# A change to a kernel

A Trainium2 kernel in Tile. Each change is traced through the code before it is run; then its result is given, and at the end why.

## The inputs

From the reference program:

~~~python
D_MODEL = 1024
BATCH = 1
SEQ = 512
DEPTH = 1
N_META = 16
EPS = 1e-6
D_FF = 2816
MLA_HEADS = 8
MLA_Q_RANK = 256
MLA_KV_RANK = 128
MLA_NOPE = 64
MLA_ROPE = 32
MLA_V = 64
ROPE_THETA = 10000.0
Q_BLOCK = 128
GDN_HEADS = 8
GDN_DK = 64
GDN_DV = 64
CONV_K = 4
CHUNK = 64
SPLITS = (MLA_Q_RANK, MLA_KV_RANK, MLA_ROPE,
          GDN_HEADS * GDN_DK, GDN_HEADS * GDN_DK, GDN_HEADS * GDN_DV,
          GDN_HEADS, GDN_HEADS, GDN_HEADS * GDN_DV,
          D_MODEL, D_MODEL)
D_IN = sum(SPLITS)
GDN_CONV_CH = 2 * GDN_HEADS * GDN_DK + GDN_HEADS * GDN_DV
HEAD_DIM = 64
D_MIX = D_MODEL
A_HEADS = D_MIX // 2 // HEAD_DIM
A_KV = A_HEADS // 4
B_HEADS = D_MIX // 2 // HEAD_DIM
B_KV = B_HEADS // 4
D_A = A_HEADS * HEAD_DIM
D_B = B_HEADS * HEAD_DIM
KV_A = A_KV * HEAD_DIM
KV_B = B_KV * HEAD_DIM
N_HEADS_TOTAL = A_HEADS + B_HEADS
SWA_WINDOW = 128
ATTN_BLOCK = 128
CMP_LEN = 32
CMP_STRIDE = 16
CMP_HIDDEN = 256
SEL_LEN = 64
SEL_TOPK = 16
NSA_WINDOW = 512
NSA_Q_CHUNK = 32
def setup_inputs(seed=0):
    out = dict(first_inputs(seed))
    for name, value in second_inputs(seed + 1).items():
        if name != "x":
            out[name + "_2"] = value
    return out
def setup_inputs(seed=0):
    import zlib
    import numpy as np
    out = dict(_drawn_inputs(seed))
    spreads = {}
    factors = {'ffn1_norm': 5.821,
     'mix_norm': 4.563,
     'q_norm': 8.0,
     'kv_norm': 8.0,
     'gdn_norm': 7.908,
     'ffn2_norm': 7.483,
     'final_norm': 2.902,
     'b_ada_2': 8.0,
     'norm_gain_2': 5.818,
     'b_nsa_gate_2': 8.0,
     'q_gain_a_2': 8.0,
     'k_gain_a_2': 8.0,
     'sinks_2': 49.783,
     'q_gain_b_2': 8.0,
     'k_gain_cmp_2': 8.0,
     'k_gain_sel_2': 8.0,
     'k_gain_win_2': 8.0,
     'cmp_pos_k_2': 8.0,
     'cmp_pos_v_2': 3.282,
     'w_cmp_k1_2': 5.766,
     'w_cmp_k2_2': 5.322,
     'rel_bias_2': 4.322}
    for name, (base, spread) in spreads.items():
        noise = np.random.default_rng([zlib.crc32(name.encode()), seed]).standard_normal(out[name].shape)
        drawn = base * np.exp(spread * noise) if base else spread * noise
        out[name] = __import__('jax').numpy.asarray(drawn.astype(out[name].dtype))
    for name, factor in factors.items():
        out[name] = (out[name] * factor).astype(out[name].dtype)
    return out
~~~

## The kernel

This version passes the check below. Parts that the changes do not touch are left out, as marked.

~~~python
import math
from contextlib import ExitStack
from itertools import chain
import numpy as np
import concourse.bass as bass
import concourse.tile as tile
from concourse import mybir
F32 = mybir.dt.float32
F32R = mybir.dt.float32r
U8 = mybir.dt.uint8
AF = mybir.ActivationFunctionType
ALU = mybir.AluOpType
AX = mybir.AxisListType
PSUM = bass.MemoryType.PSUM
DRAM = bass.MemoryType.DRAM
NM = 16
S = 512
NT = S + NM
D = 1024
KD = 8
FF = 2816
KF = FF // 128
HF = KF // 2
EPS = 1e-6
BIG = 1e30
XB = [(NM + 128 * i, 128) for i in range(4)]
MB = (0, NM)
HALVES = [(0, 264), (264, 264)]
FULL = [(0, 512)]
BA_C, Q_C, K_C, V_C, CQ_C, CKV_C, Z_C, GM_C, GG_C = "ba", "q", "k", "v", "cq", "ckv", "z", "gm", "gg"
WIN_ORDER = ["k0", "k1", "k2", "k3", "q0", "q1", "q2", "q3", "v0", "v1", "v2", "v3", "cq0", "cq1", "ckv", "ba",
             "z0", "z1", "z2", "z3"] + [f"gm{i}" for i in range(8)] + [f"gg{i}" for i in range(8)]
def _cols(w, m):
    k = w.shape[0] // 128
    n = w.shape[1] // 128
    return np.ascontiguousarray(w.reshape(k, 128, n, 128).transpose(2, 1, 0, 3))
def _vec(v):
    return np.ascontiguousarray(v.reshape(-1, 128).T)
class Pack:
    def __init__(self):
        self.parts, self.at, self.n = [], {}, 0
    def add(self, name, a):
        a = np.asarray(a, np.float32).reshape(128, -1)
        self.at[name] = (self.n, a.shape[1])
        self.parts.append(a)
        self.n += a.shape[1]
    def get(self):
        return np.ascontiguousarray(np.concatenate(self.parts, 1))
def _t5_bucket(n):
    n = np.maximum(n, 0)
    nf = np.maximum(n, 1).astype(np.float32)
    large = 16 + (np.log(nf / np.float32(16)) / np.float32(math.log(8.0)) * np.float32(16)).astype(np.int32)
    return np.where(n < 16, n, np.minimum(large, 31))
# ... lines 54 to 169 left out
def weave(main, side=(), rate=1.0):
    side, due = iter(side), 0.0
    for _ in main:
        due += rate
        while due >= 1:
            next(side, None)
            due -= 1
    for _ in side:
        pass
def body(tc, A, out, VAT, CAT, tap=lambda name, ap: None):
    nc = tc.nc
    V, SC, G, T, SY = nc.vector, nc.scalar, nc.gpsimd, nc.tensor, nc.sync
    es = ExitStack()
    def pool(name, bufs=1, side="left", st=es, **k):
        return st.enter_context(tc.tile_pool(name=name, bufs=bufs, side=side, **k))
    def scope():
        st = ExitStack()
        es.callback(st.close)
        return st
    const = pool("const")
    psum = pool("psum", 1, space=PSUM)
# ... lines 191 to 194 left out
    def col(t, at, n, j=None):
        o, w = at[n]
        return t[:, o:o + w] if j is None else t[:, o + j:o + j + 1]
    cst = const.tile([128, A["cst0"].shape[1]], F32, name="cst")
    vec = const.tile([128, A["vec"].shape[1]], F32, name="vec")
    C = lambda n: col(cst, CAT, n)
    W = lambda n, j=None: col(vec, VAT, n, j)
# ... lines 202 to 204 left out
    hT = hp.tile([128, KD, NT], F32, name="hT")
    SY.dma_start(out=vec, in_=A["vec"])
    turn = {}
    ALL = "01234567"
    def bank(group=ALL):
        i = turn.get(group, 0)
        turn[group] = i + 1
        b = group[i % len(group)]
        return psum.tile([128, 512], F32, tag="b" + b, name="b" + b)
    feed, fed = [], []
    def split_weights(src, shape):
        n = int(np.prod(shape[1:]))
        raw = wp.tile([128, 1024], F32, tag="wraw", name="wraw", bufs=4)
        hi = wp.tile([128, 1024], F32R, tag="whi", name="whi", bufs=2)
        lo = wp.tile([128, 1024], F32R, tag="wlo", name="wlo", bufs=2)
# ... lines 220 to 227 left out
    AHEAD = 1
    def prefetch(n):
        while feed and len(fed) < n:
            fed.append(split_weights(*feed.pop(0)))
    def next_w():
        prefetch(AHEAD + 1)
        return fed.pop(0)
    def feed_block(src, K, step=8):
        for o in range(0, K, step):
            n = min(step, K - o)
            feed.append((src[:, o:o + n], (128, n, 128)))
    def split_x(hi, lo, src, scale=None):
        if scale is None:
            SC.activation(hi, src, AF.Copy)
            V.tensor_sub(lo, src, hi.bitcast(F32))
        else:
            SC.activation(hi, src, AF.Copy, scale=scale)
            V.scalar_tensor_tensor(lo, src, scale, hi.bitcast(F32), op0=ALU.mult, op1=ALU.subtract)
    def mm3(ps, wh, wl, xh, xl, start, stop):
        T.matmul(ps, lhsT=wh, rhs=xh, start=start, stop=False)
        T.matmul(ps, lhsT=wh, rhs=xl, start=False, stop=False)
        T.matmul(ps, lhsT=wl, rhs=xh, start=False, stop=stop)
    def mm_steps(banks, K, xh, xl, halves):
        k = 0
        while k < K:
            wh, wl = next_w()
            n = wh.shape[1]
            for kk in range(n):
                c = k + kk
                for b, (o, m) in zip(banks, halves):
                    T.matmul(b[:, :m], lhsT=wh[:, kk], rhs=xh[:, c, o:o + m], start=c == 0, stop=False)
                for b, (o, m) in zip(banks, halves):
                    T.matmul(b[:, :m], lhsT=wh[:, kk], rhs=xl[:, c, o:o + m], start=False, stop=False)
                for b, (o, m) in zip(banks, halves):
                    T.matmul(b[:, :m], lhsT=wl[:, kk], rhs=xh[:, c, o:o + m], start=False, stop=c == K - 1)
                if kk % 2:
                    yield
            k += n
    def mm_block(*args):
        for _ in mm_steps(*args):
            pass
    def rpow(dst, src):
        G.tensor_tensor(out=dst, in0=src, in1=C("mhalf")[0:src.shape[0], 0:src.shape[1]], op=ALU.pow)
    def token_rsqrt(acc, blocks, nfeat, name, grp=ALL):
        p = bank(grp)
        for j, (o, n) in enumerate(blocks):
            T.matmul(p[:n, j:j + 1], lhsT=acc[:, o:o + n], rhs=ones[:, 0:1], start=True, stop=True)
        nb = len(blocks)
        v = sm.tile([128, 8], F32, tag="tv", name="tv")
        r = sm.tile([128, 8], F32, tag=name, name=name, bufs=1)
        if nb > 4:
            V.memset(v[:, 4:5], 1.0)
            V.tensor_scalar(v[:NM, 4:5], p[:NM, 4:5], 1.0 / nfeat, EPS, op0=ALU.mult, op1=ALU.add)
        V.tensor_scalar(v[:, 0:4], p[:, 0:4], 1.0 / nfeat, EPS, op0=ALU.mult, op1=ALU.add)
        rpow(r[:, :nb], v[:, :nb])
        return r
    def rows(dst, r, meta, grp=ALL):
        dg = sm.tile([128, 4, 128], F32, tag="diag", name="diag", bufs=1)
        V.tensor_tensor(out=dg, in0=ident.unsqueeze(1).to_broadcast([128, 4, 128]),
                        in1=r[:, 0:4].unsqueeze(2).to_broadcast([128, 4, 128]), op=ALU.mult)
        p = bank(grp)
        T.matmul(p, lhsT=ones, rhs=dg.rearrange("p a b -> p (a b)"), start=True, stop=True)
        o = NM if meta else 0
        SC.activation(dst[:, o:o + S], p, AF.Copy)
        if meta:
            d2 = sm.tile([NM, NM], F32, tag="diag2", name="diag2", bufs=1)
            V.tensor_scalar(d2, ident[:NM, :NM], r[:NM, 4:5], None, op0=ALU.mult)
            p2 = bank(grp)
            T.matmul(p2[:, :NM], lhsT=ones[:NM, :], rhs=d2, start=True, stop=True)
            SC.activation(dst[:, 0:NM], p2[:, :NM], AF.Copy)
    def add_square(acc, src, first, tp):
        if first:
            SC.activation(acc, src, AF.Square)
        else:
            q = tp.tile([128, src.shape[1]], F32, tag="sq", name="sq", bufs=2)
            SC.activation(q, src, AF.Square)
            V.tensor_add(acc, acc, q)
    def feed_ffn(n):
        for hf in range(2):
            for m in range(HF):
                for q in range(2):
                    feed_block(A["wgu" + n][hf * HF + m, q], KD, 8 if feed else 4)
            for m in range(KD):
                feed_block(A["wdn" + n][m, :, hf * HF:(hf + 1) * HF], HF)
    feed_ffn("1")
    for i in range(len(WIN_ORDER)):
        feed_block(A["win"][i], KD)
    def ffn(h, n_tok, o0, halves, R, xh, xl, scales, done, step=None):
        with ExitStack() as st:
            gp = pool("ffn_g", st=st)
            tp = pool("ffn_t", 2, st=st)
            gh = gp.tile([128, HF, n_tok], F32R, name="gh")
            gl = gp.tile([128, HF, n_tok], F32R, name="gl")
            for hf in range(2):
                for m in range(HF):
                    pg = [bank() for _ in halves]
                    mm_block(pg, KD, xh, xl, halves)
                    pu = [bank() for _ in halves]
                    mm_block(pu, KD, xh, xl, halves)
                    if hf == m == 0:
                        scales()
                    g = tp.tile([128, n_tok], F32, tag="g", name="g")
                    u = tp.tile([128, n_tok], F32, tag="u", name="u")
                    t = tp.tile([128, n_tok], F32, tag="t", name="t")
                    for b, (o, w) in zip(pg, halves):
                        V.tensor_mul(g[:, o:o + w], b[:, :w], R[:, o:o + w])
                    SC.activation(t, g, AF.Tanh, scale=0.5)
                    for b, (o, w) in zip(pu, halves):
                        V.tensor_mul(u[:, o:o + w], b[:, :w], R[:, o:o + w])
                    V.scalar_tensor_tensor(g, t, 1.0, g, op0=ALU.add, op1=ALU.mult)
                    V.tensor_mul(u, u, g)
                    split_x(gh[:, m], gl[:, m], u)
                    if step:
                        step()
                for m in range(KD):
                    pd = [bank() for _ in halves]
                    mm_block(pd, HF, gh, gl, halves)
                    for b, (o, w) in zip(pd, halves):
                        hs = h[:, m, o0 + o:o0 + o + w]
                        V.scalar_tensor_tensor(hs, b[:, :w], 0.25, hs, op0=ALU.mult, op1=ALU.add)
                    if hf == 1:
                        done(m, tp)
    R = big.tile([128, NT], F32, name="R")
    accq = big.tile([128, NT], F32, name="accq")
    xst = scope()
    xp = pool("xg", side="right", st=xst)
    xh = xp.tile([128, KD, NT], F32R, name="xh")
    xl = xp.tile([128, KD, NT], F32R, name="xl")
    warm = sm.tile([128, 8], F32, tag="tv", name="warm")
    V.memset(warm, 0.0)
    SC.activation(warm, warm, AF.Tanh)
    for k0, n in ((0, 1), (1, 1), (2, 2), (4, 2), (6, 2)):
        SY.dma_start(out=hT[:, k0:k0 + n], in_=A["xT"][:, k0:k0 + n])
        if k0 in (0, 2):
            prefetch(1 + k0 // 2)
        for k in range(k0, k0 + n):
            split_x(xh[:, k], xl[:, k], hT[:, k], W("ffn1_norm", k))
    SY.dma_start(out=cst, in_=A["cst0"])
    def scales1():
        for k in range(KD):
            add_square(accq, hT[:, k], k == 0, sm)
        rows(R, token_rsqrt(accq, XB + [MB], D, "r1"), True)
    def next1(m, tp):
        add_square(accq, hT[:, m], m == 0, tp)
    ffn(hT, NT, 0, HALVES, R, xh, xl, scales1, next1)
    R2 = big.tile([128, NT], F32, name="R2")
    hD = dram.tile([128, KD, S], F32, name="hD")
    for m in range(KD):
        split_x(xh[:, m], xl[:, m], hT[:, m], W("mix_norm", m))
        SY.dma_start(out=hD[:, m], in_=hT[:, m, NM:])
    tap("h1", hT)
    if tap("stop1", None):
        return es.close()
    hst.close()
    bD = dram.tile([16, 128 * 384], F32, name="bD")
    def distances():
        with ExitStack() as st:
            tp = pool("bias", 1, side="right", st=st)
            c5 = tp.tile([128, A["cst3"].shape[1]], F32, name="c5")
            SY.dma_start(out=c5, in_=A["cst3"])
            rel = tp.tile([32, 16], F32, name="rel")
            SC.dma_start(out=rel, in_=A["rel"])
            bv = tp.tile([16, 768], F32, name="bv")
            for a in range(2):
                p = bank()
                T.matmul(p[:16, 0:384], lhsT=rel, rhs=col(c5, CAT, "t5")[:32, a * 384:a * 384 + 384], start=True, stop=True)
                V.tensor_add(bv[:, a * 384:a * 384 + 384], p[:16, 0:384], col(c5, CAT, "t5m")[:16, a * 384:a * 384 + 384])
            for a in range(2):
                SC.dma_start(out=bD[8 * a:8 * a + 8].rearrange("h (r c) -> h r c", r=128),
                             in_=bv[8 * a:8 * a + 8, a * 384:a * 384 + 384].unsqueeze(1).to_broadcast([8, 128, 384]))
    feed.append((A["wmv"], (128, 512)))
    for hp in range(4):
# ... lines 400 to 408 left out
    zs = kp.tile([128, 4, S], F32, name="zs")
    og = kp.tile([128, 4, S], F32, name="og")
    thD = dram.tile([128, 16, S], F32, name="thD")
    kp = pool("keep", st=mst)
    qh = kp.tile([128, 2, S], F32R, name="qh")
    ql = kp.tile([128, 2, S], F32R, name="ql")
    ch = kp.tile([128, NT], F32R, name="ch")
    cl = kp.tile([128, NT], F32R, name="cl")
    krope = kp.tile([128, NT], F32, name="krope")
    cm = kp.tile([128, A["cst2"].shape[1]], F32, name="cm")
    SY.dma_start(out=cm, in_=A["cst2"])
    CM = lambda n: col(cm, CAT, n)
    s2p = pool("s2", st=s2st)
    s2 = s2p.tile([128, 12, NT], F32, name="s2")
    msk = s2p.tile([128, 7, 2, 128], U8, name="msk")
    ba = s2p.tile([16, NT], F32, name="ba")
    gtp = pool("gate_t", 2, side="right", st=ost)
    cq = gtp.tile([128, 2, S], F32, name="cq", bufs=1)
    ckv = gtp.tile([128, NT], F32, name="ckv", bufs=1)
    def win(name, banks, tp, cin):
        key = name.rstrip("0123456789")
        j = int(name[len(key):] or 0)
        halves = HALVES if key in ("q", "k", "v", "ba", "ckv") else [(NM, S)]
        pp = [bank(banks) for _ in halves]
        yield from mm_steps(pp, KD, xh, xl, halves)
        if name == WIN_ORDER[0]:
            rows(R2, token_rsqrt(accq, XB + [MB], D, "r2"), True)
        if name == WIN_ORDER[1]:
            distances()
        if key in ("q", "k", "v"):
            i = {"q": 0, "k": 4, "v": 8}[key] + j
            for p, (o, w) in zip(pp, HALVES):
                V.tensor_mul(cin[:, 3 + o:3 + o + w], p[:, :w], R2[:, o:o + w])
            y = tp.tile([128, NT], F32, tag="cy", name="cy")
# ... lines 443 to 445 left out
            t = tp.tile([128, NT], F32, tag="ct", name="ct")
            SC.activation(t, y, AF.Tanh, scale=0.5)
            V.scalar_tensor_tensor(s2[:, i], t, 1.0, y, op0=ALU.add, op1=ALU.mult)
        elif key == "ba":
            for p, (o, w) in zip(pp, HALVES):
                V.tensor_mul(ba[:, o:o + w], p[0:16, :w], R2[0:16, o:o + w])
                V.tensor_mul(krope[64:128, o:o + w], p[64:128, :w], R2[64:128, o:o + w])
        elif key == "ckv":
            for p, (o, w) in zip(pp, HALVES):
                V.tensor_mul(ckv[:, o:o + w], p[:, :w], R2[:, o:o + w])
        elif key == "cq":
            V.tensor_mul(cq[:, j], pp[0], R2[:, NM:])
        elif key == "z":
            zr = gtp.tile([128, S], F32, tag="gr", name="zr", bufs=3)
            V.tensor_mul(zr, pp[0], R2[:, NM:])
            t = gtp.tile([128, S], F32, tag="gt", name="zt")
            SC.activation(t, zr, AF.Tanh, scale=0.5)
            V.scalar_tensor_tensor(zs[:, j], t, 1.0, zr, op0=ALU.add, op1=ALU.mult)
            G.tensor_scalar(zs[:, j], zs[:, j], W("gdn_norm", 0), 0.5, op0=ALU.mult, op1=ALU.mult)
        else:
            gr = gtp.tile([128, S], F32, tag="gr", name="gr", bufs=3)
            V.tensor_mul(gr, pp[0], R2[:, NM:])
            SC.activation(gr, gr, AF.Tanh, scale=0.5)
            SY.dma_start(out=thD[:, j + (8 if key == "gg" else 0)], in_=gr)
    N_FIRST = 16
    with ExitStack() as st:
        tp = pool("conv_t", 2, side="right", st=st)
        cins = [tp.tile([128, NT + 3], F32, name=f"cin{i}", bufs=1) for i in range(3)]
        for c in cins:
            V.memset(c[:, 0:3], 0.0)
        for lv in range(7):
            mf = gtp.tile([128, 2, 128], F32, tag="gt", name="mf")
# ... lines 478 to 486 left out
    def latent():
        grp = bk["side"]
        aq = sm.tile([128, NT], F32, tag="sq", name="aq", bufs=2)
        SC.activation(aq[:, :S], cq[:, 0], AF.Square)
        aq2 = sm.tile([128, NT], F32, tag="sq", name="aq2", bufs=2)
        SC.activation(aq2[:, :S], cq[:, 1], AF.Square)
        V.tensor_add(aq[:, :S], aq[:, :S], aq2[:, :S])
        yield
        rq = token_rsqrt(aq, [(128 * i, 128) for i in range(4)], 256, "rq", grp)
        akv = sm.tile([128, NT], F32, tag="sq", name="akv", bufs=2)
        SC.activation(akv, ckv, AF.Square)
        yield
        rkv = token_rsqrt(akv, XB + [MB], 128, "rkv", grp)
        V.tensor_mul(krope[64:128], krope[64:128], CM("tabk")[64:128])
        kr = gtp.tile([128, NT], F32, tag="gt", name="kr")
# ... lines 502 to 505 left out
        rw = gtp.tile([128, NT], F32, tag="gr", name="rw", bufs=3)
        rows(rw, rq, False, grp)
        yield
        for k in range(2):
            V.tensor_mul(cq[:, k], cq[:, k], rw[:, :S])
            split_x(qh[:, k], ql[:, k], cq[:, k], W("q_norm", k))
        yield
        rw = gtp.tile([128, NT], F32, tag="gr", name="rw2", bufs=3)
        rows(rw, rkv, True, grp)
        yield
        V.tensor_mul(ckv, ckv, rw)
        split_x(ch, cl, ckv, W("kv_norm", 0))
        yield
    gp = pool("gdn", st=s2st)
    tpa = pool("gdn_a", 1, st=s2st)
    pools = {False: tpa}
    cg = gp.tile([128, A["cst1"].shape[1]], F32, name="cg")
    SY.dma_start(out=cg, in_=A["cst1"])
    CG = lambda n: col(cg, CAT, n)
    beta = gp.tile([128, 5, 8], F32, name="beta")
    sa = gp.tile([128, 5, 8], F32, name="sa")
    e1 = gp.tile([128, 5, 8], F32, name="e1")
    e2 = gp.tile([128, 5, 8], F32, name="e2")
    se = gp.tile([128, 5, 8], F32, name="se")
    ea = gp.tile([128, 8], F32, name="ea")
    gg = gp.tile([128, 5, 8], F32, name="gg")
    gs = gp.tile([128, 128], F32, name="gs")
    ge = gp.tile([128, 128], F32, name="ge")
    egl = gp.tile([128, 4, 4], F32, name="egl")
    be = gp.tile([128, 5, 8], F32, name="be")
    nb = gp.tile([128, 5, 8], F32, name="nb")
    hbeta = gp.tile([128, 5, 8], F32, name="hbeta")
# ... lines 538 to 540 left out
    def rates():
        p = bank(bk["side"])
        V.memset(p[:, 0:80], 0.0)
        for j, (o, n) in enumerate(XB + [MB]):
            T.transpose(p[:n, j * 16:j * 16 + 16], ba[:, o:o + n], ident[:16, :16])
        pv = v3(p[:, 0:80], 5)
        SC.activation(beta, pv[:, :, 0:8], AF.Tanh, scale=0.5)
        V.tensor_scalar(beta, beta, 0.5, 0.5, op0=ALU.mult, op1=ALU.add)
        V.tensor_tensor(out=sa, in0=pv[:, :, 8:16], in1=bc4(W("dt_bias"), 5), op=ALU.add)
        yield
        SC.activation(e1, sa, AF.Abs)
        SC.activation(e1, e1, AF.Exp, scale=-1.0)
        V.tensor_scalar(e2, e1, 2.0, None, op0=ALU.add)
        V.reciprocal(e2, e2)
# ... lines 555 to 564 left out
        V.tensor_scalar(sa, sa, 0.0, None, op0=ALU.max)
        V.scalar_tensor_tensor(sa, se, 2.0, sa, op0=ALU.mult, op1=ALU.add)
# ... lines 567 to 579 left out
        yield
        gl = ge[:, 64:96].rearrange("p (b j r) -> p b j r", b=4, r=2)
        for r in range(2):
            V.tensor_copy(egl[64 * r:64 * r + 64], gl[64 * r:64 * r + 64, :, :, r])
        for b in range(5):
            V.tensor_mul(be[:, b], beta[:, b], eg(b))
        V.tensor_scalar(nb, beta, -1.0, None, op0=ALU.mult)
        V.tensor_scalar(hbeta, beta, 0.5, None, op0=ALU.mult)
# ... lines 588 to 590 left out
    TREE = ("NTt", "Tm", "U", "AT", "dt", "p1s", "on", "us", "wT")
    def tl(nm, bufs=1, meta=False):
        if meta:
            return tpa.tile([NM, 4 * NM], F32, tag=nm + "m", name=nm, bufs=bufs)
        return pools[nm in TREE].tile([128, 512], F32, tag=nm, name=nm, bufs=bufs)
    lvb = lambda q, i: bank(bk["tree"][q][i % len(bk["tree"][q])])
    def chunk_inputs(b, d):
        o, n = (XB + [MB])[b]
        meta = b == 4
        mul = lambda dst, src, f: V.tensor_tensor(out=v3(dst[:n], 8), in0=v3(src[:n], 8), in1=hb(f), op=ALU.mult)
        mulg = lambda dst, src, f: G.tensor_tensor(out=v3(dst[:n], 8), in0=v3(src[:n], 8), in1=hb(f), op=ALU.mult)
        ss = tpa.tile([128, 24], F32, tag="ss", name="ss", bufs=2)
        rs = tpa.tile([128, 24], F32, tag="rs", name="rs", bufs=2)
# ... lines 604 to 648 left out
        for nm, src, bufs in todo:
# ... lines 650 to 701 left out
    def tree(b, d):
# ... lines 703 to 707 left out
        for lv in range(1, levels):
# ... lines 709 to 725 left out
            for q in range(2):
                U, Tm, t = d["U"][q], d["T"][q], p1s[q]
                if last and n == 128:
                    pu = lvb(q, lv % 2)
                    for i in range(4):
                        T.matmul(pu[0:64, i * 64:i * 64 + 64], lhsT=t[64:128, i * 64:i * 64 + 64],
                                 rhs=U[64:128, i * 128 + 64:i * 128 + 128], start=True, stop=True)
                    V.tensor_copy(v3(U, 4)[0:64, :, 64:128], v3(pu[0:64, 0:256], 4))
                    yield
                    continue
                if not last:
# ... lines 737 to 739 left out
                    V.copy_predicated(v3(Tm[:n, :w], 4), mk(lv, 0), v3(pt[:n, :w], 4))
                pu = lvb(q, lv % 2)
                for i in range(4):
                    T.matmul(sl(pu, i), lhsT=sl(t, i), rhs=sl(U, i), start=True, stop=True)
                V.copy_predicated(v3(U[:n, :w], 4), mk(lv, 1), v3(pu[:n, :w], 4))
                yield
    state = [None]
    def scan(b, d):
        n = NM if b == 4 else 128
        pu = bank(bk["side"])
        for h in range(8):
            T.matmul(pu[:n, h * 64:h * 64 + 64], lhsT=d["U"][h % 2][:n, (h // 2) * n:(h // 2) * n + n],
                     rhs=d["vb"][:n, h * 64:h * 64 + 64], start=True, stop=True)
        vn = tl("vn", 2)
        us = tl("us") if b < 4 else vn
        SC.activation(us[:n], pu[:n], AF.Copy)
        yield
        old = state[0]
# ... lines 758 to 772 left out
        if b != 3:
# ... lines 774 to 777 left out
            new = tpa.tile([128, 4, 64], F32, tag="St", name="St", bufs=2)
# ... lines 779 to 787 left out
        ss = tpa.tile([128, 24], F32, tag="ss", name="sso", bufs=2)
        rs = tpa.tile([128, 24], F32, tag="rs", name="rso", bufs=2)
        sq = tl("sqt")
        ot = tl("on")
        for q in range(2):
            r = slice(64 * q, 64 * q + 64)
            po = bank(bk["side"])
            for j in range(4):
                c = slice(j * 64, j * 64 + 64)
                h = 2 * j + q
                T.matmul(po[:, c], lhsT=d["qeT"][r, j, :], rhs=old[r, j, :], start=True, stop=False)
                T.matmul(po[:, c], lhsT=d["AT"][q][:, j * 128:j * 128 + 128], rhs=vn[:, h * 64:h * 64 + 64], start=False, stop=True)
            SC.activation(par_(ot, q), v3(po[:, 0:256], 4), AF.Copy)
            yield
# ... lines 802 to 805 left out
        V.tensor_tensor(out=v3(ot, 8), in0=v3(ot, 8), in1=hb(rs[:, 0:8]), op=ALU.mult)
# ... lines 807 to 810 left out
        V.tensor_tensor(out=og[:, :, b * 128:b * 128 + 128], in0=v3(p, 4), in1=zs[:, :, b * 128:b * 128 + 128], op=ALU.mult)
        yield
    D_ = {b: {} for b in (4, 0, 1, 2, 3)}
# ... lines 814 to 835 left out
    QB, SB, TB, OB = "01", "234", "56", "7"
# ... lines 837 to 839 left out
    Vt = mp.tile([128, 5, 512], F32, name="Vt")
    NK = 4
    Kh = [tq.tile([128, NT], F32R, name=f"Kh{i}", bufs=1) for i in range(NK)]
    Kl = [tq.tile([128, NT], F32R, name=f"Kl{i}", bufs=1) for i in range(NK)]
    split_x(Kh[0][64:128], Kl[0][64:128], krope[64:128])
    for i in range(1, NK):
        for t in (Kh, Kl):
            G.tensor_scalar(t[i][64:128], t[0][64:128].bitcast(F32), 1.0, 0.0, op0=ALU.mult, op1=ALU.add)
    wvh, wvl = next_w()
    for j, (o, n) in enumerate(XB + [MB]):
        p = bank(ALL)
        mm3(p[:n], ch[:, o:o + n], cl[:, o:o + n], wvh, wvl, True, True)
        (V.tensor_copy if j % 2 else SC.copy)(Vt[:n, j], p[:n])
    wm, Q = [None], {}
    def project(h):
# ... lines 855 to 862 left out
        q = tq.tile([128, S], F32, tag="q", name="q")
        V.scalar_tensor_tensor(q, p, -(96.0 ** -0.5), CM("tabk")[:, NM:], op0=ALU.mult, op1=ALU.mult)
        Q[h] = tq.tile([128, S], F32R, tag="Qh", name="Qh"), tq.tile([128, S], F32R, tag="Ql", name="Ql")
        split_x(*Q[h], q)
        if par == 0:
            for o, w in HALVES:
                p = bank(QB)
                mm3(p[:, :w], wh[:, 512:640], wl[:, 512:640], ch[:, o:o + w], cl[:, o:o + w], True, True)
                for a in range(2):
                    i = (h + a) % NK
                    split_x(Kh[i][0:64, o:o + w], Kl[i][0:64, o:o + w], p[64 * a:64 * a + 64, :w])
    def scores(hp, d):
        d["pn"] = []
        for h in (2 * hp, 2 * hp + 1):
            i3 = h % NK
            Qh, Ql = Q.pop(h)
            pn = mp.tile([128, 4, NT], F32, tag="pn", name="pn", bufs=4)
            d["pn"].append(pn)
            for i in (3, 2, 1, 0):
                nk = NM + 128 * (i + 1)
                parts = [(0, nk)] if nk <= 512 else [(0, 264), (264, 264)]
                mx = sm.tile([128, 4], F32, tag="mx", name="mx", bufs=6)
                for n_, (o, w) in enumerate(parts):
# ... lines 886 to 888 left out
                    V.tensor_tensor_reduce(out=pn[:, i, o:o + w], in0=p[:, :w], in1=CM("causal")[:, NT - nk + o:NT - nk + o + w],
                                           op0=ALU.add, op1=ALU.min, scale=1.0,
                                           scalar=BIG if n_ == 0 else mx[:, 0:1], accum_out=mx[:, n_:n_ + 1])
                last = len(parts) - 1
                SC.activation(pn[:, i, :nk], pn[:, i, :nk], AF.Exp, scale=-1.0, bias=mx[:, last:last + 1], accum_out=mx[:, 2:3])
                V.reciprocal(mx[:, 3:4], mx[:, 2:3])
                G.tensor_scalar(pn[:, i, :nk], pn[:, i, :nk], mx[:, 3:4], 1.0, op0=ALU.mult, op1=ALU.mult)
# ... lines 896 to 899 left out
    def outputs(hp, d):
# ... lines 901 to 904 left out
        for par in range(2):
# ... lines 906 to 908 left out
            t = mp.tile([NM, S], F32, tag=f"M{par}", name="Mt", bufs=1)
            SC.activation(t, pm[:NM], AF.Copy)
            Mt.append(t)
            yield
        late = []
        for js in ((0,), (1,), (2, 3)):
            Pt = []
            for par in range(2):
# ... lines 917 to 922 left out
                t = mp.tile([128, o], F32, tag=f"P{js[0]}{par}", name="Pt", bufs=1)
# ... lines 924 to 928 left out
                yield
                if late and par == 0:
                    late.pop()()
                    yield
            def weighted(js=js, Pt=Pt):
                if js[0] == 0:
                    for par in range(2):
                        T.matmul(po[rs[par]], lhsT=Vt[:NM, 4, vs[par]], rhs=Mt[par], start=True, stop=False)
                o = 0
                for j in js:
                    for par in range(2):
                        T.matmul(po[rs[par], j * 128:], lhsT=Vt[:, j, vs[par]], rhs=Pt[par][:, o:o + S - j * 128], start=False, stop=j == 3)
                    o += S - j * 128
            late.append(weighted)
        late.pop()()
        yield
        SC.activation(om[:, hp], po, AF.Copy)
# ... lines 946 to 955 left out
    ogh, ogl = m1.tile([128, 4, S], F32R, name="ogh"), m1.tile([128, 4, S], F32R, name="ogl")
    yg = m1.tile([128, KD, S], F32, name="yg")
    def merge_gdn():
        for j in range(4):
            split_x(ogh[:, j], ogl[:, j], og[:, j])
        yield
        for m in range(KD):
            SY.dma_start(out=yg[:, m], in_=thD[:, 8 + m])
        for m in range(KD):
            p = bank("01")
            yield from mm_steps([p], 4, ogh, ogl, FULL)
            V.scalar_tensor_tensor(yg[:, m], yg[:, m], 1.0, p, op0=ALU.add, op1=ALU.mult)
# ... lines 968 to 974 left out
    xh = x2p.tile([128, KD, S], F32R, name="xh2")
    xl = x2p.tile([128, KD, S], F32R, name="xl2")
    h2p = pool("h2", side="right", st=h2st)
    h2 = h2p.tile([128, KD, S], F32, name="h2")
    with ExitStack() as st:
        tp = pool("merge", 1, st=st)
        omh, oml = tp.tile([128, 4, S], F32R, name="omh"), tp.tile([128, 4, S], F32R, name="oml")
        mh, ml = tp.tile([128, KD, S], F32R, name="mh"), tp.tile([128, KD, S], F32R, name="ml")
        for j in range(4):
            split_x(omh[:, j], oml[:, j], om[:, j])
        for m in range(KD):
            ta = tp.tile([128, S], F32, tag="ta", name="ta", bufs=2)
            SY.dma_start(out=ta, in_=thD[:, m])
            p = bank()
            mm_block([p], 4, omh, oml, FULL)
            V.scalar_tensor_tensor(ta, ta, 1.0, p, op0=ALU.add, op1=ALU.mult)
            V.tensor_add(ta, ta, yg[:, m])
            split_x(mh[:, m], ml[:, m], ta)
        for m in range(KD):
            SY.dma_start(out=h2[:, m], in_=hD[:, m])
        for m in range(KD):
            p = bank()
            mm_block([p], KD, mh, ml, FULL)
            V.scalar_tensor_tensor(h2[:, m], p, 0.5, h2[:, m], op0=ALU.mult, op1=ALU.add)
            add_square(accq[:, :S], h2[:, m], m == 0, sm)
            split_x(xh[:, m], xl[:, m], h2[:, m], W("ffn2_norm", m))
    m1st.close()
    gst.close()
    XS = [(128 * i, 128) for i in range(4)]
    def scales2():
        rows(R, token_rsqrt(accq, XS, D, "r3"), False)
    tap("h2", h2)
    if tap("stop5", None):
        return es.close()
    ast = scope()
    apl = pool("ada", side="right", st=ast)
    madd = apl.tile([128, 3, 1024], F32, name="madd")
    csil = apl.tile([128, 8], F32, name="csil")
    SC.activation(csil, W("c"), AF.Tanh, scale=0.5)
    V.tensor_scalar(csil, csil, 0.5, 0.5, op0=ALU.mult, op1=ALU.add)
    V.tensor_mul(csil, csil, W("c"))
    ada_todo = [(k, q) for k in range(KD) for q in range(3)]
    def ada_step():
        if not ada_todo:
            return
        k, q = ada_todo.pop(0)
        raw = apl.tile([128, 1024], F32, tag="wada", name="wada", bufs=2)
        SY.dma_start(out=raw, in_=A["wada"][k, :, q * 1024:(q + 1) * 1024])
        if k == 0:
            V.tensor_scalar(madd[:, q], raw, csil[:, 0:1], None, op0=ALU.mult)
        else:
            V.scalar_tensor_tensor(madd[:, q], raw, csil[:, k:k + 1], madd[:, q], op0=ALU.mult, op1=ALU.add)
    accx = accq[:, :S]
    accf = R2[:, :S]
    def next2(m, tp):
        add_square(accx, h2[:, m], m == 0, tp)
        q = tp.tile([128, S], F32, tag="sq", name="sqf", bufs=2)
        SC.activation(q, h2[:, m], AF.Square, scale=W("final_norm", m))
        if m == 0:
            V.tensor_copy(accf, q)
        else:
            V.tensor_add(accf, accf, q)
# ... lines 1037 to 1049 left out
    def step2():
        ada_step()
        if len(ada_todo) > 20:
            ada_step()
# ... lines 1054 to 1058 left out
    mod = bp.tile([128, 24], F32, name="mod")
# ... lines 1060 to 1064 left out
    g2 = bp.tile([128, 8], F32, name="g2")
    V.scalar_tensor_tensor(g2, mod[:, 8:16], 1.0, W("ng2"), op0=ALU.add, op1=ALU.mult)
    V.tensor_mul(g2, g2, W("final_norm"))
    hgate = bp.tile([128, 8], F32, name="hgate")
    V.tensor_scalar(hgate, mod[:, 16:24], 0.5, None, op0=ALU.mult)
    p = bank()
    for j, (o, n) in enumerate(XS):
        T.matmul(p[:, j:j + 1], lhsT=accx[:, o:o + n], rhs=ones[:, 0:1], start=True, stop=True)
        T.matmul(p[:, 4 + j:5 + j], lhsT=accf[:, o:o + n], rhs=ones[:, 0:1], start=True, stop=True)
    ssv = bp.tile([128, 8], F32, name="ssv")
    rf = bp.tile([128, 8], F32, name="rf")
# ... lines 1076 to 1082 left out
    V.tensor_mul(rf[:, 4:8], ssv[:, 4:8], rf[:, 0:4])
    rows(R, rf[:, 4:8], False)
    for m in range(KD):
        a = sm.tile([128, NT], F32, tag="sq", name="hm", bufs=2)[:, :S]
        V.scalar_tensor_tensor(a, h2[:, m], g2[:, m:m + 1], R[:, :S], op0=ALU.mult, op1=ALU.mult)
        SC.activation(xh[:, m], a, AF.Identity, bias=mod[:, m:m + 1])
        V.scalar_tensor_tensor(xl[:, m], a, mod[:, m:m + 1], xh[:, m].bitcast(F32), op0=ALU.add, op1=ALU.subtract)
    rows(R2, rf[:, 0:4], False)
    xD = dram.tile([128, KD, S], F32, name="xD")
    for m in range(KD):
# ... lines 1093 to 1098 left out
    KAh, KAl, KWh, KWl, KSh, KSl = ([bp.tile([128, n], F32R, name=f"{nm}{g}") for g in range(2)] for nm, n in
                                    (("KAh", S), ("KAl", S), ("KWh", S), ("KWl", S), ("KSh", S + 32), ("KSl", S + 32)))
    VT = {nm: bp.tile([128, 4, 128], F32, name=nm) for nm in ("va", "vs", "vw")}
    qan = bp.tile([128, 4, 512], F32, name="qan")
    qbn = bp.tile([128, 4, 512], F32, name="qbn")
    zz = bp.tile([128, 8, S], F32, name="zz")
    GB = bp.tile([128, 4, 24], F32, name="GB")
    VC = [bp.tile([128, 4, 64], F32, name=f"vc{g}") for g in range(2)]
    for t in VC:
        G.memset(t, 0.0)
    qga = bp.tile([128, 2], F32, name="qga")
    V.tensor_scalar(qga[:, 0:1], W("q_gain_a_2", 0), -0.125, None, op0=ALU.mult)
    V.tensor_scalar(qga[:, 1:2], W("q_gain_b_2", 0), -0.125, None, op0=ALU.mult)
    nsink = bp.tile([128, 8], F32, name="nsink")
    V.tensor_scalar(nsink, W("sinks_2"), -1.0, None, op0=ALU.mult)
    PG, TG = "0123", "4567"
    with ExitStack() as st:
        tp = pool("pr_t", 2, st=st)
        def tok_group(n):
            pp = [bank(PG) for _ in range(4)]
            for k2 in range(4):
                wh, wl = next_w()
                for kk in range(2):
                    k = 2 * k2 + kk
                    for tb in range(4):
                        t = slice(tb * 128, tb * 128 + 128)
                        T.matmul(pp[tb][:, :n], lhsT=xh[:, k, t], rhs=wh[:, kk], start=k == 0, stop=False)
                        T.matmul(pp[tb][:, :n], lhsT=xh[:, k, t], rhs=wl[:, kk], start=False, stop=False)
                        T.matmul(pp[tb][:, :n], lhsT=xl[:, k, t], rhs=wh[:, kk], start=False, stop=k == 7)
            return pp
        def head_norm(ps, n):
            sq = tp.tile([128, 512], F32, tag="hsq", name="hsq")
            r = tp.tile([128, 16], F32, tag="hr", name="hr", bufs=4)
            o = 0
            for p in ps:
                w = p.shape[1]
                SC.activation(sq[:, o:o + w], p, AF.Square)
                o += w
            V.reduce_sum(r[:, 0:n], v3(sq[:, :o], n), axis=AX.X)
            V.tensor_scalar(r[:, 0:n], r[:, 0:n], 1.0 / 64, EPS, op0=ALU.mult, op1=ALU.add)
            rpow(r[:, 8:8 + n], r[:, 0:n])
            return r[:, 8:8 + n]
        def key_norm(pp, o, r_of, dst_h, dst_l, off, gain):
            kns = []
            for tb in range(4):
                kn = tp.tile([128, 2, 2, 64], F32, tag="knd", name="knd", bufs=4)
                src = v3(pp[tb][:, o:o + 128], 2).unsqueeze(2).to_broadcast([128, 2, 2, 64])
                V.tensor_tensor(out=kn, in0=src, in1=r_of[tb].unsqueeze(2).unsqueeze(3).to_broadcast([128, 2, 2, 64]), op=ALU.mult)
                kns.append(kn)
            for g in range(2):
                p = bank(TG)
                for tb in range(4):
                    T.transpose(p[:, tb * 128:tb * 128 + 128], kns[tb][:, g].rearrange("p a b -> p (a b)"), ident)
                split_x(dst_h[g][:, off:off + S], dst_l[g][:, off:off + S], p, gain)
        pp = tok_group(512)
        rr = []
# ... lines 1155 to 1174 left out
        key_norm(pp, 0, rr, KWh, KWl, 0, W("k_gain_win_2", 0))
        SC.activation(GB, GB, AF.Tanh, scale=0.5)
        V.tensor_scalar(GB, GB, 0.5, 0.5, op0=ALU.mult, op1=ALU.add)
        V.tensor_scalar(GB[:, 0, 0:24:3], GB[:, 0, 0:24:3], C("rowok"), None, op0=ALU.mult)
        kc2 = []
        for i in range(10):
            p = bank(PG)
            mm_block([p], KD, xh, xl, FULL)
            if i < 2:
                kt = tp.tile([128, S], F32, tag="kt", name="kt")
                SC.activation(kt, p, AF.Copy)
                k2 = tp.tile([128, 2, S], F32, tag="kc2", name="kc2")
# ... lines 1187 to 1191 left out
            else:
                t = tp.tile([128, S], F32, tag="zt", name="zt")
                SC.activation(t, p, AF.Tanh, scale=0.5)
                V.scalar_tensor_tensor(zz[:, i - 2], t, 1.0, p, op0=ALU.add, op1=ALU.mult)
        for ci, nm in enumerate("kv"):
            w2 = tp.tile([128, 2, 64], F32, tag="wc2", name="wc2")
            SC.dma_start(out=w2, in_=A["wc2" + nm])
            fl = tp.tile([128, 16, 2, 32], F32, tag="fl", name="fl", bufs=1)
# ... lines 1200 to 1207 left out
            fh = tp.tile([128, 1024], F32R, tag="fh", name="fh", bufs=1)
            fo = tp.tile([128, 1024], F32R, tag="fo", name="fo", bufs=1)
            split_x(fh, fo, f2)
            p = bank(PG)
            for c4 in range(4):
                wh, wl = next_w()
                for c in range(4):
                    cc = 4 * c4 + c
                    ls = slice(cc * 64, cc * 64 + 64)
                    T.matmul(p[:64, :256], lhsT=fh[:, ls], rhs=wh[:, c], start=cc == 0, stop=False)
                    T.matmul(p[:64, :256], lhsT=fh[:, ls], rhs=wl[:, c], start=False, stop=False)
                    T.matmul(p[:64, :256], lhsT=fo[:, ls], rhs=wh[:, c], start=False, stop=cc == 15)
            hd = tp.tile([64, 256], F32, tag="hd", name="hd")
            SC.activation(hd, p[:64, :256], AF.Tanh, scale=0.5)
            V.scalar_tensor_tensor(hd, hd, 1.0, p[:64, :256], op0=ALU.add, op1=ALU.mult)
            p = bank(TG)
            for c in range(2):
                T.transpose(p[:, c * 64:c * 64 + 64], hd[:, c * 128:c * 128 + 128], ident[:64, :64])
            hT_ = tp.tile([128, 128], F32, tag="hdT", name="hdT")
            SC.activation(hT_, p[:, 0:128], AF.Copy, scale=0.5)
            p = bank(TG)
            for c in range(2):
# ... lines 1230 to 1234 left out
            else:
                sq = tp.tile([64, 64], F32, tag="csq", name="csq")
                r = tp.tile([64, 4], F32, tag="cr", name="cr")
# ... lines 1238 to 1240 left out
                kd = tp.tile([64, 2, 64], F32, tag="kd", name="kd")
# ... lines 1242 to 1245 left out
                for g in range(2):
                    split_x(KSh[g][:, 0:32], KSl[g][:, 0:32], p[:, 32 * g:32 * g + 32], W("k_gain_cmp_2", 0))
    x2st.close()
    tap("qan", qan); tap("qbn", qbn); tap("zz", zz); tap("GB", GB)
# ... lines 1250 to 1254 left out
    yt = yp.tile([128, 8, S], F32, name="yt")
    def skew(h):
        return bD[h, 0:128 * 383].rearrange("(t c) -> t c", t=128)[:, 0:256]
    SG, RG, OG = "0123", "45", "67"
    with ExitStack() as st:
        tp = pool("at_t", 1, st=st)
        rs = [slice(64 * par, 64 * par + 64) for par in range(2)]
        def normalise(pn, i, cols, r, f):
            V.reciprocal(r, r)
            G.tensor_scalar(pn[:, i, cols], pn[:, i, cols], r, f, op0=ALU.mult, op1=ALU.mult)
        def evacuate(par, dst, src):
            if par:
                SC.activation(dst, src, AF.Copy)
            else:
                V.tensor_copy(dst, src)
        def queries(qn, hp):
            p = bank(RG)
            for tb in range(4):
                T.transpose(p[:, tb * 128:tb * 128 + 128], qn[:, tb, hp * 128:hp * 128 + 128], ident)
            return p
        shared = {}
        def queries_a(hp):
            p = queries(qan, hp)
            qh = tp.tile([128, S], F32R, tag="qs", name="qh", bufs=4)
            ql = tp.tile([128, S], F32R, tag="qs", name="ql", bufs=4)
            split_x(qh, ql, p, qga[:, 0:1])
            shared[hp] = qh, ql
        def queries_b(hp):
            p = queries(qbn, hp)
            qs = []
            for par in range(2):
                q = tp.tile([128, S], F32R, tag="qs", name="qs", bufs=4)
                hi, lo = rs[par], rs[1 - par]
                SC.activation(q[hi], p[hi], AF.Copy, scale=qga[hi, 1:2])
                V.scalar_tensor_tensor(q[lo], p[hi], qga[hi, 1:2], q[hi].bitcast(F32), op0=ALU.mult, op1=ALU.subtract)
                qs.append(q)
            shared[4 + hp] = qs
        def scores_a(hp, d):
            g = hp // 2
            ba_ = []
            for par in range(2):
                t = tp.tile([128, 256], F32, tag=f"ba{par}", name="ba_", bufs=2)
# ... lines 1297 to 1300 left out
            for par in range(2):
# ... lines 1302 to 1305 left out
                pn = tp.tile([128, 4, 512], F32, tag="pn", name="pna", bufs=4)
                mx = tp.tile([128, 8], F32, tag="mx", name="mxa", bufs=4)
                d["pn"].append(pn)
                V.tensor_copy(pn[:, :, 256:257], nsink[:, h:h + 1].unsqueeze(1).to_broadcast([128, 4, 1]))
                for i in (3, 2, 1, 0):
# ... lines 1311 to 1316 left out
                    V.tensor_tensor_reduce(out=pn[:, i, c0:256], in0=p[:, c0:256], in1=ba_[par][:, c0:256], op0=ALU.add, op1=ALU.min,
                                           scale=1.0, scalar=nsink[:, h:h + 1], accum_out=mx[:, i:i + 1])
                    SC.activation(pn[:, i, c0:257], pn[:, i, c0:257], AF.Exp, scale=-1.0, bias=mx[:, i:i + 1], accum_out=mx[:, 4 + i:5 + i])
                    normalise(pn, i, slice(c0, 256), mx[:, 4 + i:5 + i], 1.0)
                    yield
        def outputs_a(hp, d):
# ... lines 1323 to 1325 left out
            for part in (pair[:4], pair[4:]):
                Pt = []
                for par in range(2):
# ... lines 1329 to 1332 left out
                    t = tp.tile([128, 512], F32, tag=f"P0{par}", name="Pa", bufs=1)
# ... lines 1334 to 1344 left out
        bias = [tp.tile([128, 512], F32, name=f"bias{i}") for i in range(4)]
# ... lines 1346 to 1348 left out
        def scores_b(hp, br, d):
# ... lines 1350 to 1356 left out
            for par in range(2):
# ... lines 1358 to 1362 left out
                pn = tp.tile([128, 4, 512], F32, tag="pn", name="pnb", bufs=4)
                mx = tp.tile([128, 8, 4], F32, tag="mxb", name="mxb", bufs=4)
                d["pn"].append(pn)
                if br == 0:
                    pc = tp.tile([128, 4, 32], F32, tag="pc", name="pc", bufs=4)
                    d["pc"].append(pc)
                for i in (3, 2, 1, 0):
# ... lines 1370 to 1372 left out
                    for n_, (o, w) in enumerate(parts):
                        p = bank(SG)
                        T.matmul(p[:, :w], lhsT=q[:, i * 128:i * 128 + 128], rhs=kh[:, o:o + w], start=True, stop=False)
                        T.matmul(p[:, :w], lhsT=q[:, i * 128:i * 128 + 128], rhs=kl[:, o:o + w], start=False, stop=True)
                        skip = off if n_ == 0 else 0
                        if skip:
                            V.tensor_tensor_reduce(out=pc[:, i], in0=p[:, :32], in1=cmpm[:, i], op0=ALU.add, op1=ALU.min,
                                                   scale=1.0, scalar=BIG, accum_out=m_(0))
                        a, z = o + skip - off, o + w - off
                        V.tensor_tensor_reduce(out=pn[:, i, a:z], in0=p[:, skip:w], in1=bt[par][:, 512 - nk + a:512 - nk + z],
                                               op0=ALU.add, op1=ALU.min, scale=1.0, scalar=BIG if n_ == 0 else m_(2),
                                               accum_out=m_(2) if n_ < len(parts) - 1 else m_(1))
                    SC.activation(pn[:, i, :nk], pn[:, i, :nk], AF.Exp, scale=-1.0, bias=m_(1), accum_out=m_(4))
                    normalise(pn, i, slice(0, nk), m_(4), GB[:, i, 3 * h + 1 + br:3 * h + 2 + br])
                    yield
                if br == 0:
                    V.tensor_tensor(out=pc, in0=pc, in1=hb(mx[:, 0], 32), op=ALU.subtract)
                    SC.activation(pc, pc, AF.Exp, scale=-1.0)
                    V.reduce_sum(mx[:, 3], pc, axis=AX.X)
                    V.reciprocal(mx[:, 3], mx[:, 3])
# ... lines 1393 to 1395 left out
        def outputs_b(hp, br, d):
            g = hp // 2
            if br == 0:
# ... lines 1399 to 1402 left out
                pct = tp.tile([128, 256], F32, tag="pct", name="pct", bufs=2)
# ... lines 1404 to 1406 left out
            vt = VT["vs" if br == 0 else "vw"]
            late = []
            for js in ((0,), (1,), (2, 3)):
                Pt = []
                for par in range(2):
# ... lines 1412 to 1417 left out
                    t = tp.tile([128, o], F32, tag=f"P{js[0]}{par}", name="Pb", bufs=1)
                    evacuate(par, t, p[:, :o])
                    Pt.append(t)
                    yield
                    if late and par == 0:
                        late.pop()()
                        yield
                def late_pv(js=js, Pt=Pt):
                    if br == 0 and js[0] == 0:
                        for i in range(4):
                            for par in range(2):
                                T.matmul(po[rs[par], i * 128:i * 128 + 128], lhsT=VC[g][:, i], rhs=pct[:, par * 128:par * 128 + 128],
                                         start=i == 0, stop=False)
                    o = 0
                    for j in js:
                        for par in range(2):
                            T.matmul(po[rs[par], j * 128:], lhsT=vt[:, j, g * 64:g * 64 + 64], rhs=Pt[par][:, o:o + S - j * 128],
                                     start=False, stop=br == 1 and j == 3)
                        o += S - j * 128
                late.append(late_pv)
# ... lines 1438 to 1454 left out
    with ExitStack() as st:
        op = pool("out", 2, st=st)
        yh, yl = op.tile([128, KD, S], F32R, name="yh", bufs=1), op.tile([128, KD, S], F32R, name="yl", bufs=1)
        for m in range(KD):
            split_x(yh[:, m], yl[:, m], yt[:, m])
        for m in range(KD):
            xt = op.tile([128, S], F32, tag="xt", name="xt", bufs=3)
# ... lines 1462 to 1467 left out
def kernel(**inputs):
# ... lines 1469 to 1473 left out
    for name, a in arrays.items():
        key = f"in_{name}_dram"
        feeds[key] = np.ascontiguousarray(a)
        A[name] = nc.dram_tensor(key, a.shape, mybir.dt.from_np(a.dtype), kind="ExternalInput").ap()
    out = nc.dram_tensor("out_0_dram", (KD, 128, S), F32, kind="ExternalOutput").ap()
# ... lines 1479 to 1483 left out
~~~

## The check

Each version is built for the chip and then run in the instruction-level simulator with its race detector on. The run must end, and the outputs must be finite and agree with the reference within bounds. A version can fail by a data race, a semaphore race, a deadlock, NaN or inf, wrong values, a read of memory that it has not written, or a refusal by the build. The simulator fills memory that was never written with NaN and refuses most reads of bytes that still belong to an earlier tile. Tile gives a tile its slot at its first write; tiles of one tag take their slots in the order in which the code first writes them, while other ready work may be reordered; a deadlock over slots is found when the kernel is built.

## Change 1, to the kernel above

~~~diff
--- before.py
+++ after.py
@@ -319,24 +319,28 @@
             gh = gp.tile([128, HF, n_tok], F32R, name="gh")
             gl = gp.tile([128, HF, n_tok], F32R, name="gl")
             for hf in range(2):
+                late = None
                 for m in range(HF):
                     pg = [bank() for _ in halves]
                     mm_block(pg, KD, xh, xl, halves)
+                    if late:
+                        scales()
+                        late()
                     pu = [bank() for _ in halves]
                     mm_block(pu, KD, xh, xl, halves)
-                    if hf == m == 0:
-                        scales()
-                    g = tp.tile([128, n_tok], F32, tag="g", name="g")
-                    u = tp.tile([128, n_tok], F32, tag="u", name="u")
-                    t = tp.tile([128, n_tok], F32, tag="t", name="t")
-                    for b, (o, w) in zip(pg, halves):
-                        V.tensor_mul(g[:, o:o + w], b[:, :w], R[:, o:o + w])
-                    SC.activation(t, g, AF.Tanh, scale=0.5)
-                    for b, (o, w) in zip(pu, halves):
-                        V.tensor_mul(u[:, o:o + w], b[:, :w], R[:, o:o + w])
-                    V.scalar_tensor_tensor(g, t, 1.0, g, op0=ALU.add, op1=ALU.mult)
-                    V.tensor_mul(u, u, g)
-                    split_x(gh[:, m], gl[:, m], u)
+                    def gated(m=m, pg=pg, pu=pu):
+                        g = tp.tile([128, n_tok], F32, tag="g", name="g")
+                        u = tp.tile([128, n_tok], F32, tag="u", name="u")
+                        t = tp.tile([128, n_tok], F32, tag="t", name="t")
+                        for b, (o, w) in zip(pg, halves):
+                            V.tensor_mul(g[:, o:o + w], b[:, :w], R[:, o:o + w])
+                        SC.activation(t, g, AF.Tanh, scale=0.5)
+                        for b, (o, w) in zip(pu, halves):
+                            V.tensor_mul(u[:, o:o + w], b[:, :w], R[:, o:o + w])
+                        V.scalar_tensor_tensor(g, t, 1.0, g, op0=ALU.add, op1=ALU.mult)
+                        V.tensor_mul(u, u, g)
+                        split_x(gh[:, m], gl[:, m], u)
+                    late = gated if hf == m == 0 else gated()
                     if step:
                         step()
                 for m in range(KD):
~~~

### Trace

1. Hunks, in order. There is one hunk, inside `ffn`.
 - `late = None` is set once per `hf`. It is a Python name only.
 - After the `pg` matmuls of a trip, `if late: scales(); late()` is added. It touches `R`, `accq`, `hT`, the tags `sq`, `tv`, `r1`, `diag`, `diag2`, and whichever banks `scales` draws from `turn["01234567"]`.
 - `if hf == m == 0: scales()` after the `pu` matmuls is removed.
 - The gating arithmetic moves into `def gated(m=m, pg=pg, pu=pu)`, touching the tags `g`, `u`, `t`, the tiles `gh`, `gl`, and the PSUM tiles in `pg` and `pu`.
 - `late = gated if hf == m == 0 else gated()` postpones only trip (0,0). Every other trip calls at once, and `late` receives `None`.

2. Python control flow by hand, `hf = 0`.
 - Trip m=0: `late` is `None`, so there is no scales call. After `pu`, `late = gated` with defaults m=0, pg0, pu0.
 - Trip m=1: `pg` is drawn and multiplied, then `scales()` and the m=0 `late()` run. Then `pu` is drawn and `gated()` runs for m=1, leaving `late = None`.
 - Trips m=2 to m=10 gate directly.
 - For `hf = 1`, `late = None` again. At m=0 the test `hf == m == 0` is 1 == 0, false, so `gated()` runs at once.
 `scales` therefore runs exactly once per `ffn` call. Could the closure pick up the wrong m or banks? No: they are bound by `m=m, pg=pg, pu=pu`, and `halves`, `R`, `tp`, `gh`, `gl` do not change between trips.

3. Weight order. `next_w()` pops `fed` in order. `feed_ffn` appends for each m the pair `for q in range(2)`. The call order is still pg0, pu0, pg1, pu1, so each matmul gets the same weights as before. `scales` consumes no weights. That matter ends with the pairing intact.

4. Who writes `R` before its first read? `rows(R, ..., True)` inside `scales1` writes `R[:, 16:528]` by `SC.activation(dst[:, o:o + S], p, AF.Copy)` and `R[:, 0:16]` by `SC.activation(dst[:, 0:NM], p2[:, :NM], AF.Copy)`. The first `V.tensor_mul(g[:, o:o + w], b[:, :w], R[:, o:o + w])` comes in `late()`, traced after `scales()`. The read follows the writes in the code. The first half is o=0, w=264, so it reads `R[:, 0:264]`, which includes the 16 columns coming from `p2`.

5. Banks of the first `ffn` call, `halves = HALVES`, two banks per product. `bank()` takes `group[i % 8]` from one counter, and every tag `b0` to `b7` has one slot, because `psum = pool("psum", 1, space=PSUM)`. No printed line before the call uses `bank()`: it is defined after the constants, and the lines up to `ffn(hT, ...)` only split and load. Taking the start as 0:
 - pg0: i=0, 1, banks b0, b1.
 - pu0: i=2, 3, banks b2, b3.
 - pg1: i=4, 5, banks b4, b5.
 - `token_rsqrt`: `p = bank(grp)`, i=6, bank b6.
 - `rows`: `p = bank(grp)`, i=7, bank b7.
 - `rows` with `meta` true: `p2 = bank(grp)`, i=8, bank b0.
 The start value is immaterial: `p2` is eight draws after the first bank of pg0, so it always lands on that same tag. Parts of `split_weights` are marked as left out; nothing printed in it or in `mm_steps` draws a bank.

6. Question: is b0 free when `p2` is first written? The tile holding b0 is pg0[0]. Its reader is in `gated` for m=0: `V.tensor_mul(g[:, o:o + w], b[:, :w], R[:, o:o + w])`, with o=0. In the changed code that reader comes only after `scales()` returns, at `late()`. So at the `T.matmul(p2[:, :NM], lhsT=ones[:NM, :], rhs=d2, ...)` the old tile still has an access to come.

7. Following it round.
 - The `p2` matmul is the first write of the new b0 tile. It needs the only slot of b0, so it waits for the release of pg0[0].
 - The release of a tile depends on all its accessors, and the `tensor_mul` for o=0 is one of them.
 - That `tensor_mul` reads `R[:, 0:264]`, so it waits for `SC.activation(dst[:, 0:NM], p2[:, :NM], AF.Copy)`.
 - That activation reads `p2`, so it waits for the `p2` matmul.
 The cycle is closed. Reordering of other ready work cannot open it, because each edge is a data dependency or the single slot, and tiles of one tag are first written in code order.

8. Comparison with the version before. There `scales()` ran after pu0 with the counter at 4: b4, b5 and b6 went to `token_rsqrt`, `rows` and `p2`, none held by pg0 or pu0. The two extra draws of pg1 between are what carry `p2` round to b0. The eight banks are also all that PSUM has, 8 × 2 KiB per partition by the Trainium skill's PSUM page; the tiles here fill one each, so no ninth slot exists.

9. Could this be a data race or a stale read instead? Tile makes the new tile wait for the old one's release instead of overwriting it, so no instruction reads b0 bytes of the wrong tile; the schedule simply cannot be completed, and the build looks for exactly such slot cycles.

10. Second call of `ffn`, on 512 tokens. One bank per product: pg0, pu0, pg1, then `scales2` draws two (`rows(R, ..., False)` takes no `p2`). Five consecutive tags are distinct, so no tag wraps round. `step` for m=0 runs before the postponed gating; `ada_step`, as printed, touches `madd`, `csil` and `wada` only. Nothing is added to the fault there.

11. Other places. The tags `g`, `u`, `t` have two slots and are first written in the order m=0, m=1, matching the calls. `gh[:, 0]` and `gl[:, 0]` are written before the down products, which come after the m loop. The operands and engines of the moved instructions are unchanged, so none becomes illegal. `accq` is completed inside `scales1` before `next1` overwrites it much later.

12. Weighing. One fault stands, and it holds on every schedule: the `p2` matmul of `rows` needs bank b0, whose release needs the postponed `tensor_mul`, which needs `R[:, 0:16]` from `p2`. It belongs to the first `ffn` call and is expected to be met at build time, before any value is computed. The forecast is a deadlock over a PSUM slot.

Verdict before the run: it deadlocks (chance of passing: 3 in 100).

### Result

The version deadlocked.

~~~text
DeadlockException: Deadlock detected!
Tile mf_4309 (needed by I-4310, InstDMACopy from kernel.py::482) is waiting for a slot of tag 'gt' of pool 'gate_t' (bufs=2); all of that tag's slots are held by mf_4303, mf_4306.
Tile b2_356 (needed by I-364, InstMatmult from kernel.py::258) is waiting for a slot of tag 'b2' (without tag= or offset=, a tile's tag is its name) of pool 'psum' (bufs=1); all of that tag's slots are held by b2_187.
Tile whi_426 (needed by I-429, InstActivation from kernel.py::225) is waiting for a slot of tag 'whi' (without tag= or offset=, a tile's tag is its name) of pool 'weights' (bufs=2); all of that tag's slots are held by whi_246, whi_358.
Tile b4_424 (needed by I-432, InstMatmult from kernel.py::258) is waiting for a slot of tag 'b4' (without tag= or offset=, a tile's tag is its name) of pool 'psum' (bufs=1); all of that tag's slots are held by b4_243.
Tile b0_340 (needed by I-341, InstMatmult from kernel.py::296) is waiting for a slot of tag 'b0' (without tag= or offset=, a tile's tag is its name) of pool 'psum' (bufs=1); all of that tag's slots are held by b0_131.
Tile wraw_673 (needed by I-676, InstDMACopy from kernel.py::224) is waiting for a slot of tag 'wraw' (without tag= or offset=, a tile's tag is its name) of pool 'weights' (bufs=4); all of that tag's slots are held by wraw_425, wraw_481, wraw_549, wraw_605.
If the tiles on a line above must be live at the same time, raise bufs= for their tag or give some of them another tag.
  line 1483, in kernel: with tile.TileContext(nc) as tc:
~~~

## Trying a fix

Steps 5 to 7 found it: `b0_340`, needed by I-341 at line 296, is `p2` of `rows`, and `b0_131` is pg0[0]. The other lines of the message follow. The meta scales need banks outside the six held, with later draws unchanged.

~~~diff
--- before.py
+++ after.py
@@ -371,5 +371,6 @@
         for k in range(KD):
             add_square(accq, hT[:, k], k == 0, sm)
-        rows(R, token_rsqrt(accq, XB + [MB], D, "r1"), True)
+        rows(R, token_rsqrt(accq, XB + [MB], D, "r1", "76"), True, "76")
+        turn[ALL] += 3
     def next1(m, tp):
         add_square(accq, hT[:, m], m == 0, tp)
~~~

The scales now use b7, b6 and b7 again; the last only waits for the read that fills `v`. None of the three is held by pg0, pu0 or pg1, so R no longer needs the postponed gating. Advancing the common counter by three keeps every later `bank()` draw, including those around R2, where it was. pu1 takes b1 and b2 after the gating. The risk is an ordering hazard in left-out lines, which seems small. Chance of passing: 90 in 100.

The patched version passed the check.

The run confirms that moving the draws of `scales1` to b7, b6, b7 cures the deadlock; the patched version was not run on a chip. That "The other lines of the message follow" is only likely for the `whi`, `wraw` and `mf` lines. `turn[ALL] += 3` sends pu1 to b1 and b2, so pu1 waits for the postponed gating, an overlap that b6 and b7 would leave open. `scales2` needs no mending.

## Why change 1 failed

The deciding rule, one slot per tag kept until every reader is done, comes from `bufs=1` in the code and from the message: a helper must not draw a bank whose remaining reader needs what the helper computes through that draw.

On a chip. The build stops while the instructions are being ordered, so no program exists and nothing reaches a chip.

The trace in hindsight. The forecast was right. Steps 5 to 7 decided it: the draw numbers, `p2` on b0 and the edges of the cycle recount correctly. Step 8's b4, b5, b6 for the earlier version is also right.

Step 5 is loose where it says the lines up to `ffn(hT, ...)` "only split and load": `V.memset(warm, 0.0)` and a Tanh on `warm` stand there too. Neither draws a bank, so the count holds.

Step 10 rests on left-out lines: the second `ffn` call, and so its one bank per product, is not printed. The patched version leaves `scales2` as it was and passed, which agrees with that step.

The result settles that reordering could not open the cycle, and that the build meets it. The trace named no second fault, and the patched version showed none.

To carry over. When a change defers the readers of round-robin PSUM tiles, one slot to a tag, past a helper that draws from the same rotation, count the draws from the oldest unread tile: if the helper reaches that tag and the deferred reader needs a result that comes through that draw, the build deadlocks.
